# A change to a kernel

A Trainium2 kernel in raw Bass for eight cores. Each change is traced through the code before it is run; then its result is given, and at the end why.

## The inputs

From the reference program:

~~~python
D_MODEL = 1024
BATCH = 16
SEQ = 2048
DEPTH = 2
DEC_BATCH = 32
DEC_SEQ = 64
PAST_LEN = 4096
CHUNK = 64
GMLP_CHUNK = 128
GMLP_GROUPS = 4
GMLP_WIDTH = D_MODEL
GMLP_GROUP_DIM = GMLP_WIDTH // GMLP_GROUPS
HGRN_EXPAND = 128
HGRN_HEADS = D_MODEL // HGRN_EXPAND
HGRN_DK = HGRN_EXPAND
HGRN_DV = D_MODEL // HGRN_HEADS
HGRN_QK_WIDTH = HGRN_HEADS * HGRN_DK
HGRN_WIDTH = HGRN_HEADS * HGRN_DV
HGRN_BLOCK = 16
N_BRANCH = 2
IN_SIZES = (GMLP_WIDTH, GMLP_WIDTH, GMLP_WIDTH, HGRN_QK_WIDTH, HGRN_QK_WIDTH, HGRN_WIDTH, HGRN_WIDTH, D_MODEL, D_MODEL)
IN_COLS = sum(IN_SIZES)
EPS = 1e-6
kernel_name = "gmlp_hgrn2_gated_streaming_step"
def setup_inputs(seed: int = 0) -> dict:
    key = jax.random.key(seed)
    ks = jax.random.split(key, 24)
    nrm = jax.random.normal
    D = D_MODEL
    return {
        "x_prompt": nrm(ks[0], (BATCH, SEQ, D), jnp.float32),
        "x_sample": nrm(ks[1], (DEC_BATCH, DEC_SEQ, D), jnp.float32),
        "state_hgrn": 0.5 * nrm(ks[2], (DEPTH, DEC_BATCH, HGRN_HEADS, HGRN_DK, HGRN_DV), jnp.float32),
        "c_prompt": nrm(ks[3], (BATCH, D), jnp.float32),
        "c_sample": nrm(ks[4], (DEC_BATCH, D), jnp.float32),
        "w_ada": 0.5 * D ** -0.5 * nrm(ks[5], (DEPTH, D, 3 * D), jnp.float32),
        "b_ada": 0.01 * nrm(ks[6], (DEPTH, 3 * D), jnp.float32),
        "norm_g": 1.0 + 0.05 * nrm(ks[7], (DEPTH, D), jnp.float32),
        "w_in": D ** -0.5 * nrm(ks[8], (DEPTH, D, IN_COLS), jnp.float32),
        "ln_v_g": 1.0 + 0.05 * nrm(ks[9], (DEPTH, GMLP_WIDTH), jnp.float32),
        "ln_v_b": 0.01 * nrm(ks[10], (DEPTH, GMLP_WIDTH), jnp.float32),
        "w_s": 0.5 * GMLP_CHUNK ** -0.5 * nrm(ks[11], (DEPTH, GMLP_GROUPS, GMLP_CHUNK, GMLP_CHUNK), jnp.float32),
        "b_s": 1.0 + 0.1 * nrm(ks[12], (DEPTH, GMLP_GROUPS, GMLP_CHUNK), jnp.float32),
        "lb_raw": nrm(ks[13], (DEPTH, HGRN_QK_WIDTH), jnp.float32),
        "gnorm_g": 1.0 + 0.05 * nrm(ks[14], (DEPTH, HGRN_WIDTH), jnp.float32),
        "w_pa": GMLP_WIDTH ** -0.5 * nrm(ks[15], (DEPTH, GMLP_WIDTH, D), jnp.float32),
        "w_pb": HGRN_WIDTH ** -0.5 * nrm(ks[16], (DEPTH, HGRN_WIDTH, D), jnp.float32),
        "w_o": D ** -0.5 * nrm(ks[17], (DEPTH, D, D), jnp.float32),
        "final_g": 1.0 + 0.05 * nrm(ks[18], (D,), jnp.float32),
    }
~~~

## The kernel

This version passes the check below. Parts that the changes do not touch are left out, as marked.

~~~python
import numpy as np
import ml_dtypes
from contextlib import ExitStack
import concourse.bass as bass
import concourse.mybir as mybir
from concourse.bass_utils import run_bass_kernel_spmd
F32 = mybir.dt.float32
BF16 = mybir.dt.bfloat16
U32 = mybir.dt.uint32
AF = mybir.ActivationFunctionType
ALU = mybir.AluOpType
EPS = 1e-6
# ... lines 13 to 21 stand in the diff
    def at(self, rnd, k):
        return self.step * (min(rnd, self.first) * self.p + max(0, rnd - self.first) * self.s + k)
# ... lines 24 to 28 left out
UNITS = unit_list()
UNIT_OF = {tl: u for u, tl in enumerate(UNITS)}
NU = len(UNITS)
def shape_of(t):
    if t < NPT:
        return dict(p=True, T=512, NB=4, seq=t // 4, first=t % 4 == 0, last=t % 4 == 3, segs=[(0, 512, t // 4)])
    return dict(p=False, T=256, NB=2, seq=None, first=True, last=True, segs=[(i * 64, i * 64 + 64, 2 + i) for i in range(4)])
def weight_order():
    out = []
    for u, (t, l) in enumerate(UNITS):
        for i in range(24):
            out.append((l, i))
# ... lines 41 to 47 stand in the diff
    return 2 if b in (0, 1, 3, 6, 12, 18) else 1
def use_of(u):
    return sum(l == UNITS[u][1] for _, l in UNITS[:u])
# ... lines 51 to 54 left out
def fi_order(NB):
    if NB == 4:
        return "f0 f1 i0 f2 i1 f3 i2 f4 i3 f5 i4 f6 i5 f7 i6 i7".split()
    return "f0 f1 i0 f2 i1 f3 f4 i2 f5 i3 f6 f7".split()
def i_after(NB, s):
    fi = fi_order(NB)
    if s == 8:
# ... lines 62 to 67 stand in the diff
    nc = bass.Bass("TRN2", target_bir_lowering=False)
    dram_in = lambda name, shape, dt=F32: nc.dram_tensor(name, list(shape), dt, kind="ExternalInput").ap()
# ... lines 70 to 80 left out
    tril_d = dram_in("tril", [128, 128])
    maskf_d = dram_in("maskf", [128, 160])
# ... lines 83 to 89 left out
    with ExitStack() as es:
        def sb(name, shape, dt=F32):
            return es.enter_context(nc.sbuf_tensor("sb_" + name, list(shape), dt))
        def sem(name):
            return es.enter_context(nc.semaphore(name))
# ... lines 95 to 97 left out
        S = sb("S", [128, 2, 8, 128]); Zb = sb("Zb", [128, 2, 8, 128], BF16)
        vtok = sb("vtok", [128, 4, 1024], BF16); itok = sb("itok", [128, 4, 1024], BF16)
        kdT = sb("kdT", [128, 4, 1024], BF16); szb = sb("szb", [128, 4, 1024], BF16)
# ... lines 101 to 111 stand in the diff
        lbv = sb("lbv", [128, 8]); lnoml = sb("lnoml", [128, 8]); oml = sb("oml", [128, 8]); bk = sb("bk", [128, 2, 8])
# ... lines 113 to 118 stand in the diff
        gu4 = gu[:, :, :].rearrange("p (a c) t -> p a (c t)", a=4)
        mT = vtok[:, :, :].rearrange("p a b -> p (a b)").rearrange("p (c t) -> p c t", c=8)
# ... lines 121 to 133 left out
        def q_second(h, NB):
            return strided(qx[:, h, 0:NB, :], 160, [(192, NB), (-32, 2), (1, 32)])
        halves = lambda a: a.rearrange("p (b s t) -> p b s t", s=2, t=64)
        quarters = lambda a: a.rearrange("p (b c t) -> p b c t", c=4, t=32)
        blocks = lambda a: a.rearrange("p (b t) -> p b t", t=128)
# ... lines 139 to 156 stand in the diff
        d_cT = sem("d_cT"); d_pv = sem("d_pv"); d_c = sem("d_const"); d_k = sem("d_setup"); d_ada = [sem(f"d_ada{i}") for i in range(6)]
        d_p = [sem(f"d_cast{i}") for i in range(NW)]; d_st = [sem(f"d_kept{i}") for i in range(NW)]
# ... lines 159 to 164 stand in the diff
            first_w.append(len(unit_w))
# ... lines 166 to 168 left out
        for w, (l, b) in enumerate(order):
# ... lines 170 to 177 left out
            if is_kept(unit_w[w], b):
                n_st[i] += 16
# ... lines 180 to 186 stand in the diff
        def pe_prog(e):
# ... lines 188 to 191 left out
            def bank(tag, tick_, value, hold=False):
                i = min((j for j in range(8) if j not in held), key=lambda j: stamp[j])
                st["clock"] += 1
                stamp[i] = st["clock"]
# ... lines 196 to 203 stand in the diff
                held.discard(where[tag])
                st["clock"] += 1
                stamp[where[tag]] = st["clock"]
            def closes(tag, ins):
                st["full"] += 1
                nfull[tag] = st["full"]
                ins.then_inc(full, 1)
            def weights():
                st["w"] += 1
                w = st["w"]
                e.wait_ge(*landed[w])
                return w, wb[w % NW]
            def done(w):
                used[w] = st["full"]
# ... lines 218 to 222 left out
            def stat(tag, tk, rnd, T):
                e.wait_ge(tk.sem, tk.at(rnd, 15))
                t2 = t_rn if tag[0] == "norm" else t_rf
                p_ = bank(tag, t2, t2.at(rnd, 1))
                closes(tag, e.matmul(p_[:, :T], lhsT=onesD[:], rhs=xa[:, 0, :T], start=True, stop=True))
# ... lines 228 to 236 left out
            for u, (t, l) in enumerate(UNITS):
                q = shape_of(t)
                T, NB = q["T"], q["NB"]
# ... lines 240 to 243 left out
                def fm_group(tag, w_, j, src, tick_, value, hold=False, made=None):
                    p_ = bank(tag, tick_, value, hold)
                    for kc in range(8):
                        if made:
                            e.wait_ge(made[0].sem, made[0].at(u, (kc + 1) * made[1]))
                        ins = e.matmul(p_[:, :T], lhsT=w_[:, kc, j * 128:(j + 1) * 128], rhs=src[:, kc, :T], start=kc == 0, stop=kc == 7)
                    closes(tag, ins)
                def tok_group(tag, w_, tb, tick_, value):
                    p_ = bank(tag, tick_, value)
                    for kc in range(8):
                        ins = e.matmul(p_[:, :], lhsT=h_[:, kc, tb * 128:(tb + 1) * 128], rhs=w_[:, kc, :], start=kc == 0, stop=kc == 7)
                    closes(tag, ins)
                def ada_block(b):
                    if u != 1 or b not in ADA_AFTER:
                        return
                    i = ADA_AFTER.index(b)
# ... lines 260 to 272 stand in the diff
                        e.wait_ge(d_ada[4 + b], 16)
                        ins = mod_mm(pg, b * 24, ada_view[4 + b])
                    closes(("mod", 0, 1), ins)
                    unhold(("mod", 0, 1))
                    e.wait_ge(t_su.sem, 4)
# ... lines 278 to 306 stand in the diff
                    pe_ = bank(("Ae", u, k), t_at, t_at.at(u, 4 * k + 4))
                    ks = [ktl[:, 4 * hf + i, b * 128:(b + 1) * 128] for i in range(4)]
# ... lines 309 to 321 left out
                    for i in range(4):
                        c = i * 32
                        e.matmul(pe_[0:32, c:c + 32], lhsT=ks[i][:, 0:32], rhs=qs[i][:, 0:32], start=True, stop=True)
# ... lines 325 to 331 stand in the diff
                        n = t_S.at(u, 4 * k + 4) if q["p"] else t_S.at(u, 8 * k + 4 * sub + 4)
                        pu = bank(("U", u, k, sub), t_S, n)
# ... lines 334 to 358 left out
                for i, (kind, k) in enumerate(dense_order(NB)):
# ... lines 360 to 374 left out
                    else:
# ... lines 376 to 379 left out
                        else:
# ... lines 381 to 384 left out
                            for tb in range(NB):
                                ins = e.matmul(p_[:, tb * 128:(tb + 1) * 128], lhsT=vtok[:, tb, k * 128:(k + 1) * 128],
                                               rhs=WTs[:, 2 * var + l, (k // 2) * 128:(k // 2 + 1) * 128], start=True, stop=True)
                            closes(("sp", u, k), ins)
# ... lines 389 to 398 stand in the diff
                        outputs(n - 1)
# ... lines 400 to 431 left out
        def act_prog(e):
# ... lines 433 to 461 left out
            for u, (t, l) in enumerate(UNITS):
                q = shape_of(t)
# ... lines 464 to 475 stand in the diff
                def factors(half):
                    hs = slice(4 * half, 4 * half + 4)
                    e.activation(out=fac[:, hs, :NB, 0:7], in_=dd[:, hs, :NB, 0:7], func=AF.Exp, scale=-1.0)._wait_ge(t_df.sem, t_df.at(u, 2 * half + 2)).then_inc(t_fac.sem, 1)
                for s in range(9):
# ... lines 480 to 484 left out
                    if s < 8:
                        e.activation(out=E(r)[:, :T], in_=pbank[where[("f", u, s)]][:, :T], func=AF.Exp, scale=-1.0)._wait_ge(full, nfull[("f", u, s)]).then_inc(t_e.sem, 1)
                        e.activation(out=L(r)[:, :T], in_=E(r)[:, :T], func=AF.Ln, scale=1.0, bias=1.0)._wait_ge(t_e.sem, t_e.at(u, s + 1)).then_inc(t_L.sem, 1)
                        if l == 1:
                            e.activation(out=E(r)[:, :T], in_=L(r)[:, :T], func=AF.Exp, scale=-1.0)._wait_ge(t_L.sem, t_L.at(u, s + 1)).then_inc(t_sg.sem, 1)
                            e.activation(out=E(r)[:, :T], in_=E(r)[:, :T], func=AF.Ln, scale=oml[:, s:s + 1], bias=lbv[:, s:s + 1])._wait_ge(t_sg.sem, t_sg.at(t, s + 1)).then_inc(t_lf.sem, 1)
                    if s >= 1:
# ... lines 492 to 499 stand in the diff
                        e.wait_ge(d_s0, 64 * (l + 1))
# ... lines 501 to 507 left out
                                    e.wait_ge(t_S0.sem, 2 * q["seq"] + l + 1)
# ... lines 509 to 515 left out
                for i, (kind, k) in enumerate(dense_order(NB)):
# ... lines 517 to 526 left out
                    elif kind == "u":
                        if u == 0 and k == 0:
                            e.wait_ge(d_bo, 64)
                        e.activation(out=gu[:, k, :T], in_=pbank[where[("u", u, k)]][:, :T], func=AF.Gelu_apprx_tanh)._wait_ge(full, nfull[("u", u, k)]).then_inc(t_gu.sem, 1)
                    else:
# ... lines 532 to 547 stand in the diff
                        k = 2 * dc + j
# ... lines 549 to 564 left out
        def dve_prog(e):
# ... lines 566 to 569 left out
            e.memset(rmask[:], 1.0).then_inc(t_dc.sem, 1)
            e.memset(rmask[:, 0:512:128], 0.0)._wait_ge(t_dc.sem, 4).then_inc(t_dc.sem, 1)
# ... lines 572 to 577 stand in the diff
                e.tensor_tensor(out=mod[:, l, n0:n1, :], in0=pbank[where[tag]][:, 0:n * 6].rearrange("p (a b) -> p a b", b=6),
                                in1=pv[:, l, n0:n1].unsqueeze(2).to_broadcast([128, n, 6]), op=ALU.add).then_inc(t_mod.sem, 1)
# ... lines 580 to 584 left out
            def ada_in(i):
                e.wait_ge(full, nfull[("ada", i)])
                mod_in(1, ("ada", i), 4 * i, 4 * i + 4)
            def normed(u):
                t, l = UNITS[u]
                T = shape_of(t)["T"]
# ... lines 591 to 596 left out
            def final(t, c0, c1):
                T = shape_of(t)["T"]
# ... lines 599 to 606 left out
            for u, (t, l) in enumerate(UNITS):
                q = shape_of(t)
                T, NB, segs = q["T"], q["NB"], q["segs"]
# ... lines 610 to 624 stand in the diff
                    for v in range(4):
                        e.wait_ge(full, nfull[("rows", v)])
                        for fc in range(8):
# ... lines 628 to 654 stand in the diff
                    at = ATs[:, k % 2, :, :]
# ... lines 656 to 678 left out
                for i in range(len(dense)):
# ... lines 680 to 689 left out
                    if d >= 3 and d % 2 == 1 and (d - 3) // 2 < NB:
# ... lines 691 to 694 left out
                        else:
# ... lines 696 to 698 left out
                            e.wait_ge(t_vn.sem, t_vn.at(u, 2 * tb + 2))
                            e.tensor_tensor(out=gvt[tb % 2], in0=gvt[tb % 2], in1=bcg, op=ALU.mult).then_inc(t_vo.sem, 1)
# ... lines 701 to 713 stand in the diff
                    if i % 2 == 0 and n in (NS + 2, NS + 3):
# ... lines 715 to 751 left out
        def pool_prog(e):
            nxt = [0]
            def casts(u, i):
                w = pos[(u, i)] if i >= 0 else first_w[u] - 1
                if w + 1 < len(order) and order[w + 1][1] >= B_ADA:
                    w += 1
                for w in range(nxt[0], min(w + NW, len(order) - 1) + 1):
                    l, b = order[w]
                    if is_cast(unit_w[w], b):
                        if w >= NW:
                            e.wait_ge(full, used[w - NW])
                            if w - NW in kept:
                                e.wait_ge(*kept[w - NW])
                        e.dma_start(out=wb[w % NW][:, :, :].rearrange("p a b -> p (a b)"), in_=wall[l, b]).then_inc(d_p[w % NW], 16)
                    nxt[0] = w + 1
# ... lines 767 to 769 left out
            def sums(t, T, tk, rnd, u0):
                x_, ns = xT[t % 2], len(shape_of(t)["segs"])
# ... lines 772 to 782 stand in the diff
                    e.wait_ge(full, nfull[("norm", u - 1)])
# ... lines 784 to 791 left out
            def final_sums(t):
                u1 = UNIT_OF[(t, 1)]
                e.wait_ge(full, nfull[("norm", min(u1 + 1, NU - 1))])
                sums(t, shape_of(t)["T"], t_fs, t, u1)
# ... lines 796 to 801 left out
            for u, (t, l) in enumerate(UNITS):
# ... lines 803 to 820 stand in the diff
                    if q["p"]:
                        e.tensor_tensor(out=dd[:, hs, :NB, 4:6], in0=dd[:, hs, :NB, 3:4].to_broadcast([128, 4, NB, 2]), in1=dd[:, hs, :NB, 0:4:2], op=ALU.subtract).then_inc(t_df.sem, 1)
                    else:
                        e.tensor_tensor(out=dd[:, hs, :NB, 4:6], in0=dd[:, hs, :NB, 1:4:2], in1=dd[:, hs, :NB, 0:4:2], op=ALU.subtract).then_inc(t_df.sem, 1)
                    e.tensor_tensor(out=dd[:, hs, :NB, 6:7], in0=dd[:, hs, :NB, 2:3], in1=dd[:, hs, :NB, 0:1], op=ALU.subtract).then_inc(t_df.sem, 1)
                def decayed(h):
                    if h >= 4:
                        e.wait_ge(full, nfull[("kt", u, h - 4)])
                    e.wait_ge(t_fac.sem, t_fac.at(u, h // 4 + 1))
                    e.wait_ge(t_ek.sem, t_ek.at(u, h + 1))
                    if q["p"]:
                        e.tensor_tensor(out=halves(kd[:, h % 4, :]), in0=halves(ktl[:, h, :]), in1=fac[:, h, :, 4:6].unsqueeze(3).to_broadcast([128, 4, 2, 64]), op=ALU.mult).then_inc(t_kd.sem, 1)
                        return
                    for sub in range(2):
                        e.tensor_tensor(out=halves(kd[:, h % 4, sub * 256:(sub + 1) * 256])[:, :, sub, :], in0=halves(ktl[:, h, :T])[:, :, sub, :],
# ... lines 836 to 870 stand in the diff
                        casts(u, B_ZB)
# ... lines 872 to 875 left out
                    if kind in ("u", "za") and k % 4 == 0 and (kind, k) != ("u", 0):
                        casts(u, (B_U if kind == "u" else B_ZA) + k // 4 - 1)
                    if d >= 2 and d % 2 == 0 and (d - 2) // 2 < NB:
# ... lines 879 to 885 stand in the diff
                        e.tensor_tensor(out=rg[:, n, :], in0=ss[:, n, :], in1=mhalf[:], op=ALU.pow)._wait_ge(t_rg.sem, t_rg.at(u, n + 1)).then_inc(t_rp.sem, 1)
                        e.wait_ge(t_zb.sem, t_zb.at(u, hf * NB + b + 1))
# ... lines 888 to 894 left out
                casts(u, 13)
                if u + 1 < NU:
# ... lines 897 to 911 stand in the diff
                    e.wait_ge(*landed[w])
                    e.dma_start(out=wsc[l, b], in_=wb[w % NW][:, :, :].rearrange("p a b -> p (a b)")).then_inc(kept[w][0], 16)
# ... lines 914 to 992 left out
    identb = np.eye(128, dtype=np.float32).astype(ml_dtypes.bfloat16)
    s_, t_ = np.meshgrid(np.arange(128), np.arange(128), indexing="ij")
    c, full, none = (s_ <= t_)[:32, :32].astype(np.float32), np.ones((32, 32)), np.zeros((32, 32))
    maskf = np.block([[full, full, full, none, c], [c, full, full, none, none],
                      [none, none, none, full, c], [none, none, none, c, none]])
    return dict(identb=identb, tril=(s_ <= t_).astype(np.float32), maskf=np.ascontiguousarray(maskf, dtype=np.float32))
def host_weights(w_ada, b_ada, norm_g, w_in, ln_v_g, ln_v_b, w_s, b_s, lb_raw, gnorm_g, w_pa, w_pb, w_o, final_g):
    f = lambda a: np.asarray(a, dtype=np.float32)
    w_ada, w_in, w_pa, w_pb, w_o = f(w_ada), f(w_in), f(w_pa), f(w_pb), f(w_o)
    part = lambda k: w_in[:, :, k * 1024:(k + 1) * 1024]
    merged = []
    for dc in range(8):
# ... lines 1005 to 1011 stand in the diff
    for l in range(2):
# ... lines 1013 to 1043 left out
def kernel(x_prompt, x_sample, state_hgrn, c_prompt, c_sample, w_ada, b_ada, norm_g, w_in, ln_v_g, ln_v_b,
# ... lines 1045 to 1052 left out
    R = res.results
# ... lines 1054 to 1056 left out
    ss = np.concatenate([r["ss_out"].transpose(0, 1, 3, 2, 4) for r in R], axis=1)
# ... lines 1058 to 1060 left out
~~~

## The check

Each version is built for the chip and then run in the instruction-level simulator with its race detector on. The run must end, and the outputs must be finite and agree with the reference within bounds. A version can fail by a data race, a semaphore race, a deadlock, NaN or inf, wrong values, a read of memory that it has not written, or a refusal by the build. The simulator fills memory that was never written with NaN and refuses most reads of bytes that still belong to an earlier tile.

## Change 1, to the kernel above

~~~diff
--- before.py
+++ after.py
@@ -13,9 +13,9 @@
 D = 1024
 NT = 9
 NPT = 8
-NW = 3
+NW = 4
 NBLK = 30
-B_Q, B_FI, B_ZB, B_V, B_U, B_ZA, B_MRG, B_O, B_ADA = 0, 2, 6, 8, 10, 12, 14, 22, 24
+B_FI, B_Q, B_ZB, B_V, B_U, B_ZA, B_MRG, B_O, B_ADA = 0, 4, 6, 8, 10, 12, 14, 22, 24
 class Tick:
     def __init__(self, sem, p, s=None, first=2 * NPT, step=1):
         self.sem, self.p, self.s, self.first, self.step = sem, p, p if s is None else s, first, step
@@ -41,7 +41,7 @@
             if u == 1 and i in ADA_AFTER:
                 out.append((1, B_ADA + ADA_AFTER.index(i)))
     return out
-ADA_AFTER = [1, 6, 7, 9, 11, 13]
+ADA_AFTER = [5, 6, 7, 9, 11, 13]
 def kept_at(b):
     if b % 2 and b >= 5:
         return 0
@@ -62,6 +62,11 @@
         return [7] if NB == 4 else []
     n = fi.index(f"f{s}") + 1
     return [int(fi[n][1:])] if n < len(fi) and fi[n][0] == "i" else []
+def i_on_scalar(l, k):
+    return l == 0 and k % 2 == 1
+def i_counts(NB, l):
+    n = sum(i_on_scalar(l, k) for k in range(2 * NB))
+    return n, 2 * NB - n
 def dense_order(NB):
     return [("zb", k) for k in range(2 * NB)] + [("v", k) for k in range(2 * NB)] + [("u", k) for k in range(8)] + [("za", k) for k in range(8)]
 def build_nc():
@@ -101,11 +106,11 @@
         gu = sb("gu", [128, 8, 512], BF16); ktl = sb("ktl", [128, 8, 512], BF16)
         qx = sb("qx", [128, 8, 4, 192], BF16); kd = sb("kd", [128, 4, 512], BF16)
         fr = sb("fr", [128, 8, 512])
-        ATs = sb("ATs", [128, 2, 4, 128], BF16); sq = sb("sq", [128, 2, 512])
-        xn = sb("xn", [128, 2, 512]); xa = sb("xa", [128, 3, 512]); rT = sb("rT", [128, 512])
+        ATs = sb("ATs", [128, 2, 4, 128], BF16)
+        xn = sb("xn", [128, 2, 512]); xa = sb("xa", [128, 2, 512]); rT = sb("rT", [128, 512])
         WTs = sb("WTs", [128, 4, 512], BF16); Bsp = sb("Bsp", [128, 8, 128])
         dd = sb("dd", [128, 8, 4, 8]); fac = sb("fac", [128, 8, 4, 8])
-        rmask = sb("rmask", [128, 768]); tril = sb("tril", [128, 128]); maskA = sb("maskA", [128, 160], U32); maskf = sb("maskf", [128, 160])
+        rmask = sb("rmask", [128, 768], BF16); maskA = sb("maskA", [128, 160], U32)
         identb = sb("identb", [128, 128], BF16); onesD = sb("onesD", [128, 128])
         pv = sb("pv", [128, 2, 64]); fg = sb("fg", [128, 8]); mod = sb("mod", [128, 2, 24, 6])
         cTs = sb("cTs", [128, 8, 6]); scb = sb("scb", [128, 8, 6], BF16)
@@ -113,6 +118,7 @@
         st6 = sb("st6", [128, 4, 2, 2, 3]); mv = sb("mv", [128, 4, 2]); rsv = sb("rsv", [128, 4])
         ss = sb("ss", [128, 8, 4]); rg = sb("rg", [128, 8, 4]); mhalf = sb("mhalf", [128, 4])
         pbank = [es.enter_context(nc.psum_tensor(f"pb{i}", [128, 512], F32)) for i in range(8)]
+        tril, maskf = Bsp[:, 0, :], fac[:, 0:5, :, :].rearrange("p h b x -> p (h b x)")
         E, L, W, C = (lambda r, k=k: fr[:, 2 * k + r, :] for k in range(4))
         gvt = [fr[:, 2:4, :].rearrange("p a b -> p (a b)"), fr[:, 4:6, :].rearrange("p a b -> p (a b)")]
         gate = [fr[:, 2, :], fr[:, 3, :], fr[:, 4, :], fr[:, 5, :]]
@@ -139,18 +145,20 @@
         def tick(name, p, s=None, first=2 * NPT, step=1):
             return Tick(sem(name), p, s, first, step)
         full = sem("psum_full")
-        t_q = tick("silu_q", 16, 8); t_zb = tick("silu_zb", 8, 4); t_e = tick("exp_f", 8); t_L = tick("ln_f", 8)
-        t_sg = tick("sigmoid_f", 8, first=NPT); t_lf = tick("log_f", 8, first=NPT); t_Eq = tick("exp_q", 8); t_ek = tick("exp_k", 8); t_fac = tick("factors", 2)
+        t_q = tick("silu_q", 8); t_zb = tick("silu_zb", 8, 4); t_e = tick("exp_f", 8); t_L = tick("ln_f", 8)
+        t_sg = tick("sigmoid_f", 8, first=NPT); t_lf = tick("log_f", 8, first=NPT); t_Eq = tick("exp_q", 16, 8); t_ek = tick("exp_k", 8); t_fac = tick("factors", 2)
         t_gv = tick("gelu_v", 8, 4); t_Zb = tick("state_bf16", 32); t_sq = tick("o_squared", 32, 16)
         t_gu = tick("gelu_u", 8); t_z = tick("silu_za", 8); t_gt = tick("gate", 16); t_rn = tick("rstd_norm", 2, first=NU)
         t_rf = tick("rstd_final", 2, first=NT); t_h = tick("h_chunk", 8, 32); t_cst = tick("act_const", 0)
+        s_ia = sem("i_scalar")
+        s_id = sem("i_vector")
         t_xn = tick("x_normed", 8); t_w = tick("ln_k", 8); t_sc = tick("scan", 8)
-        t_ext = tick("ends", 8); t_rel = tick("rel", 8); t_id = tick("i_tok", 8, 4); t_kt = tick("kd_tok", 8)
+        t_ext = tick("ends", 8); t_rel = tick("rel", 8); t_qx = tick("q_rel", 16, 8); t_kt = tick("kd_tok", 8)
         t_bn = tick("bn", 12, 6); t_vn = tick("v_normed", 4); t_vo = tick("v_affine", 0, 4); t_at = tick("A_masked", 32, 16)
         t_S = tick("S_next", 32); t_yb = tick("y_b", 8, 4); t_yT = tick("y_b_feat", 8); t_s = tick("s_gate", 8)
         t_ya = tick("y_a", 8); t_mp = tick("gated", 16); t_m = tick("merged", 8); t_xu = tick("x_next", 8, 32)
         t_fy = tick("x_final", 8, first=NT); t_mod = tick("mod", 0); t_dc = tick("dve_const", 0); t_su = tick("setup", 0)
-        t_qx = tick("q_rel", 16, 8); t_arg = tick("k_arg", 8); t_df = tick("frame_diffs", 4); t_kd = tick("kd", 8, 16)
+        t_arg = tick("k_arg", 8); t_df = tick("frame_diffs", 4); t_kd = tick("kd", 8, 16)
         t_q2 = tick("q_cross", 8, 0); t_rg = tick("o_mean", 8, 4); t_rp = tick("o_rstd", 8, 4); t_zr = tick("z_rstd", 8, 4)
         t_zu = tick("z_gu", 8); t_ns = tick("norm_sums", 15, first=NU); t_fs = tick("final_sums", 15, first=NT)
         t_lv = tick("v_rstd", 8, 4); t_S0 = tick("S_zero", 0)
@@ -159,6 +167,15 @@
         d_w = [sem(f"d_w{i}") for i in range(NW)]; d_x00 = sem("d_x00"); d_x = [sem("d_x0"), sem("d_x1")]; d_y = [sem("d_y0"), sem("d_y1")]
         d_bo = sem("d_bsp_out"); d_bs = tick("d_bsp", 1, step=16); d_sp = [sem("d_sp0"), sem("d_sp1")]
         d_s0 = sem("d_s0"); d_so = sem("d_so"); d_bc = sem("d_bc"); d_vo = sem("d_vo")
+        def i_ticks(u, k=None):
+            na = nd = 0
+            for t, l in UNITS[:u]:
+                a, d = i_counts(shape_of(t)["NB"], l)
+                na, nd = na + a, nd + d
+            if k is None:
+                return na, nd
+            l = UNITS[u][1]
+            return na + sum(i_on_scalar(l, j) for j in range(k + 1)), nd + sum(not i_on_scalar(l, j) for j in range(k + 1))
         order = weight_order()
         unit_w, first_w = [], []
         for u in range(NU):
@@ -180,7 +197,7 @@
                 kept[w] = (d_st[i], n_st[i])
                 in_wsc[(l, b)] = kept[w]
         where, nfull, used = {}, {}, {}
-        ada_land = [a[:, :, :].rearrange("p a b -> p (a b)") for a in (vtok, itok, kdT, gu, ktl)] + [fr[:, 4:8, :].rearrange("p a b -> p (a b)").bitcast(BF16)]
+        ada_land = [a[:, :, :].rearrange("p a b -> p (a b)") for a in (vtok, itok, kdT, gu, szb)] + [S[:, :, :, :].rearrange("p l h v -> p (l h v)").bitcast(BF16)]
         bsp_out = [a[:, 2 * k:2 * k + 2, :].rearrange("p a b -> p (a b)").bitcast(F32).rearrange("p (c t) -> p c t", c=8) for a in (vtok, gu4) for k in range(2)]
         ada_view = [a.rearrange("p (c t) -> p c t", c=8) for a in ada_land]
         block = es.enter_context(nc.Block())
@@ -196,8 +213,8 @@
                 if hold:
                     held.add(i)
                 if freed[i] is not None:
-                    e.wait_ge(freed[i][0].sem, freed[i][1])
-                freed[i] = (tick_, value)
+                    e.wait_ge(*freed[i])
+                freed[i] = (tick_.sem if isinstance(tick_, Tick) else tick_, value)
                 where[tag] = i
                 return pbank[i]
             def unhold(tag):
@@ -260,13 +277,38 @@
                     w, w_ = weights()
                     closes(("ada", i), mod_mm(bank(("ada", i), t_mod, 5 + i), 0, w_))
                     done(w)
+                for name in fi_order(NB):
+                    k = int(name[1:])
+                    if name[0] == "f":
+                        if k % 4 == 0:
+                            wf, vf = weights()
+                        fm_group(("f", u, k), vf, k % 4, h_, t_w, t_w.at(u, k + 1), made=(t_h, ns) if k == 0 else None)
+                        if k % 4 == 3:
+                            done(wf)
+                    else:
+                        if k % NB == 0:
+                            wi, vi = weights()
+                        tok_group(("i", u, k), vi, k % NB, s_ia if i_on_scalar(l, k) else s_id, i_ticks(u, k)[0 if i_on_scalar(l, k) else 1])
+                        if k % NB == NB - 1:
+                            done(wi)
+                    if name == "i0" and u and UNITS[u - 1][1] == 1:
+                        tf = UNITS[u - 1][0]
+                        stat(("final", tf), t_fs, tf, shape_of(tf)["T"])
+                def kt(h):
+                    e.wait_ge(t_kd.sem, t_kd.at(u, (h + 1) * (1 if q["p"] else 2)))
+                    pt = bank(("kt", u, h), t_kt, t_kt.at(u, h + 1))[:, :].bitcast(BF16)
+                    for tb in range(4):
+                        ins = e.transpose(pt[:, tb * 128:(tb + 1) * 128], kd[:, h % 4, tb * 128:(tb + 1) * 128], identb[:])
+                    closes(("kt", u, h), ins)
                 for h in range(8):
                     if h % 4 == 0:
                         w, w_ = weights()
-                    fm_group(("q", u, h), w_, h % 4, h_, t_q, t_q.at(u, (h + 1) * nq), made=(t_h, ns) if h == 0 else None)
+                    fm_group(("q", u, h), w_, h % 4, h_, t_q, t_q.at(u, h + 1))
                     if h % 4 == 3:
                         done(w)
-                        ada_block(h // 4)
+                        ada_block(B_Q + h // 4)
+                    if h >= 4:
+                        kt(h - 4)
                 if u == 0:
                     pg = bank(("mod", 0, 1), t_mod, 3, hold=True)
                     for b in range(2):
@@ -278,29 +320,6 @@
                     for v in range(4):
                         p_ = bank(("rows", v), t_su, 4 + 8 * (v + 1))
                         closes(("rows", v), e.matmul(p_[:, :], lhsT=onesD[:], rhs=xT[1][:, v, :], start=True, stop=True))
-                for name in fi_order(NB):
-                    k = int(name[1:])
-                    if name[0] == "f":
-                        if k % 4 == 0:
-                            wf, vf = weights()
-                        fm_group(("f", u, k), vf, k % 4, h_, t_w, t_w.at(u, k + 1))
-                        if k % 4 == 3:
-                            done(wf)
-                    else:
-                        if k % NB == 0:
-                            wi, vi = weights()
-                        tok_group(("i", u, k), vi, k % NB, t_id, t_id.at(u, k + 1))
-                        if k % NB == NB - 1:
-                            done(wi)
-                    if name == "i0" and u and UNITS[u - 1][1] == 1:
-                        tf = UNITS[u - 1][0]
-                        stat(("final", tf), t_fs, tf, shape_of(tf)["T"])
-                def kt(h):
-                    e.wait_ge(t_kd.sem, t_kd.at(u, (h + 1) * (1 if q["p"] else 2)))
-                    pt = bank(("kt", u, h), t_kt, t_kt.at(u, h + 1))[:, :].bitcast(BF16)
-                    for tb in range(4):
-                        ins = e.transpose(pt[:, tb * 128:(tb + 1) * 128], kd[:, h % 4, tb * 128:(tb + 1) * 128], identb[:])
-                    closes(("kt", u, h), ins)
                 def scores_and_update(k):
                     b, hf = k // 2, k % 2
                     pa = bank(("A", u, k), t_at, t_at.at(u, 4 * k + 2))
@@ -325,7 +344,8 @@
                         ins = e.matmul(pe_[64:96, c:c + 32], lhsT=ks[i][:, 64:96], rhs=qs[i][:, e2:e2 + 32], start=True, stop=True, tile_position=(0, 64))
                     closes(("Ae", u, k), ins)
                     if k == 0:
-                        e.wait_ge(t_id.sem, t_id.at(u, 2 * NB))
+                        e.wait_ge(s_ia, i_ticks(u + 1)[0])
+                        e.wait_ge(s_id, i_ticks(u + 1)[1])
                     if b == 0:
                         e.wait_ge(t_kt.sem, t_kt.at(u, 4 * hf + 4))
                     for sub in range(1 if q["p"] else 2):
@@ -389,10 +409,9 @@
                         if k % 4 == 3:
                             done(w)
                             ada_block((B_U if kind == "u" else B_ZA) + k // 4)
-                    if 1 <= i <= 4:
-                        kt(2 * i - 2)
-                        kt(2 * i - 1)
-                    n = (i - 6) // 2
+                    if i < 4:
+                        kt(4 + i)
+                    n = (i - 4) // 2
                     if i % 2 == 0 and 0 <= n < NS:
                         scores_and_update(n)
                     if i % 2 == 0 and 1 <= n <= NS:
@@ -464,12 +483,7 @@
                 T, NB = q["T"], q["NB"]
                 NS = 2 * NB
                 ns = len(q["segs"])
-                for h in range(8):
-                    if q["p"]:
-                        e.activation(out=qx[:, h, :, 0:64], in_=halves(pbank[where[("q", u, h)]][:, :])[:, :, 0, :], func=AF.Silu)._wait_ge(full, nfull[("q", u, h)]).then_inc(t_q.sem, 1)
-                        e.activation(out=q_second(h, NB), in_=quarters(pbank[where[("q", u, h)]][:, :])[:, :, 2:4, :], func=AF.Silu).then_inc(t_q.sem, 1)
-                    else:
-                        e.activation(out=qx[:, h, 0:NB, 0:128], in_=blocks(pbank[where[("q", u, h)]][:, :T]), func=AF.Silu)._wait_ge(full, nfull[("q", u, h)]).then_inc(t_q.sem, 1)
+                nq = 2 if q["p"] else 1
                 if u == 0:
                     e.wait_ge(t_cst.sem, 3)
                     e.wait_ge(t_dc.sem, 3)
@@ -492,8 +506,20 @@
                         h, r = s - 1, 1 - r
                         e.wait_ge(t_rel.sem, t_rel.at(u, s))
                         e.activation(out=ktl[:, h, :T], in_=W(r)[:, :T], func=AF.Exp, scale=1.0, bias=lnoml[:, h:h + 1] if l else 0.0)._wait_ge(t_arg.sem, t_arg.at(u, s)).then_inc(t_ek.sem, 1)
-                        e.activation(out=C(r)[:, :T], in_=C(r)[:, :T], func=AF.Exp, scale=-1.0).then_inc(t_Eq.sem, 1)
+                        if q["p"]:
+                            e.activation(out=qx[:, h, :, 0:64], in_=halves(C(r))[:, :, 0, :], func=AF.Exp, scale=-1.0).then_inc(t_Eq.sem, 1)
+                            e.activation(out=q_second(h, NB), in_=quarters(C(r))[:, :, 2:4, :], func=AF.Exp, scale=-1.0).then_inc(t_Eq.sem, 1)
+                        else:
+                            e.activation(out=qx[:, h, 0:NB, 0:128], in_=blocks(C(r)[:, :T]), func=AF.Exp, scale=-1.0).then_inc(t_Eq.sem, 1)
+                    for k in i_after(NB, s):
+                        if i_on_scalar(l, k):
+                            half, tb = k // NB, k % NB
+                            e.activation(out=itok[:, tb, half * 512:(half + 1) * 512], in_=pbank[where[("i", u, k)]][:, :], func=AF.Copy)._wait_ge(full, nfull[("i", u, k)]).then_inc(s_ia, 1)
                 factors(1)
+                for h in range(8):
+                    if h >= 2:
+                        e.wait_ge(t_qx.sem, t_qx.at(u, (h - 1) * nq))
+                    e.activation(out=xn[:, h % 2, :T], in_=pbank[where[("q", u, h)]][:, :T], func=AF.Silu)._wait_ge(full, nfull[("q", u, h)]).then_inc(t_q.sem, 1)
                 def state_bf16(k):
                     b, hf = k // 2, k % 2
                     if not q["p"] and k == 0:
@@ -532,16 +558,16 @@
                         if k >= 2:
                             e.wait_ge(t_ya.sem, t_ya.at(u, k - 1))
                         e.activation(out=E(k % 2)[:, :T], in_=pbank[where[("za", u, k)]][:, :T], func=AF.Silu)._wait_ge(full, nfull[("za", u, k)]).then_inc(t_z.sem, 1)
-                    n = (i - 5) // 2
+                    n = (i - 3) // 2
                     if i % 2 and 0 <= n < NS:
                         state_bf16(n)
-                    n = (i - 8) // 2
+                    n = (i - 6) // 2
                     if i % 2 == 0 and 0 <= n < NS:
                         e.wait_ge(full, nfull[("o", u, n)])
                         for j in range(4):
                             if n >= 2:
                                 e.wait_ge(t_sq.sem, t_sq.at(u, 4 * (n - 2) + j + 1))
-                            e.activation(out=sq[:, n % 2, j * 128:(j + 1) * 128], in_=pbank[where[("o", u, n)]][:, j * 128:(j + 1) * 128], func=AF.Square, accum_out=ss[:, n, j:j + 1]).then_inc(t_sq.sem, 1)
+                            e.activation(out=C(n % 2)[:, j * 128:(j + 1) * 128], in_=pbank[where[("o", u, n)]][:, j * 128:(j + 1) * 128], func=AF.Square, accum_out=ss[:, n, j:j + 1]).then_inc(t_sq.sem, 1)
                 split = u + 1 < NU and UNITS[u + 1][0] != t
                 for dc in range(8):
                     for j in range(2):
@@ -572,6 +598,8 @@
             e.memset(rmask[:, 512:768:64], 0.0).then_inc(t_dc.sem, 1)
             e.memset(mhalf[:], -0.5).then_inc(t_dc.sem, 1)
             e.memset(ATs[:], 0.0).then_inc(t_dc.sem, 1)
+            e.wait_ge(d_c, 16 * 4)
+            e.tensor_copy(out=maskA[:], in_=maskf).then_inc(t_dc.sem, 1)
             e.tensor_scalar(out=bk[:], in0=pv[:, :, 48:56], scalar1=float(D), scalar2=None, op0=ALU.mult).then_inc(t_dc.sem, 1)
             def mod_in(l, tag, n0, n1):
                 n = n1 - n0
@@ -610,15 +638,48 @@
                 NS, ns = 2 * NB, len(segs)
                 nq = 2 if q["p"] else 1
                 x_ = xT[t % 2]
+                if not q["p"] and l == 0:
+                    e.memset(ATs[:], 0.0).then_inc(t_dc.sem, 1)
+                for s in range(9):
+                    r = s % 2
+                    if s < 8:
+                        if s >= 2:
+                            e.wait_ge(t_ek.sem, t_ek.at(u, s - 1))
+                        e.tensor_tensor(out=W(r)[:, :T], in0=pbank[where[("f", u, s)]][:, :T], in1=L(r)[:, :T], op=ALU.add)._wait_ge(t_L.sem, t_L.at(u, s + 1)).then_inc(t_w.sem, 1)
+                        if s >= 2:
+                            e.wait_ge(t_Eq.sem, t_Eq.at(u, (s - 1) * nq))
+                        if l:
+                            e.wait_ge(t_lf.sem, t_lf.at(t, s + 1))
+                        e.tensor_tensor_scan(out=C(r)[:, :T], data0=rmask[:, 0:512] if q["p"] else rmask[:, 512:768], data1=E(r)[:, :T] if l else L(r)[:, :T],
+                                             initial=0.0, op0=ALU.mult, op1=ALU.subtract if l else ALU.add).then_inc(t_sc.sem, 1)
+                        e.tensor_copy(out=dd[:, s, :NB, 0:4], in_=C(r)[:, 31:T:32].rearrange("p (b x) -> p b x", x=4))._wait_ge(t_sc.sem, t_sc.at(u, s + 1)).then_inc(t_ext.sem, 1)
+                        e.tensor_tensor(out=halves(C(r)[:, :T]), in0=halves(C(r)[:, :T]), in1=dd[:, s, :NB, 0:4:2].unsqueeze(3).to_broadcast([128, NB, 2, 64]), op=ALU.subtract)._wait_ge(t_ext.sem, t_ext.at(u, s + 1)).then_inc(t_rel.sem, 1)
+                    for k in i_after(NB, s):
+                        if not i_on_scalar(l, k):
+                            half, tb = k // NB, k % NB
+                            e.tensor_copy(out=itok[:, tb, half * 512:(half + 1) * 512], in_=pbank[where[("i", u, k)]][:, :])._wait_ge(full, nfull[("i", u, k)]).then_inc(s_id, 1)
                 if u == 0:
-                    e.wait_ge(d_c, 16 * 4)
-                    e.tensor_copy(out=maskA[:], in_=maskf[:]).then_inc(t_dc.sem, 1)
                     e.wait_ge(d_k, 16)
                     for v in range(4):
                         w4 = xT[1][:, v, :].rearrange("p (g t) -> p g t", g=4)
-                        e.tensor_tensor(out=w4, in0=w4, in1=tril[:].unsqueeze(1).to_broadcast([128, 4, 128]), op=ALU.mult).then_inc(t_su.sem, 1)
+                        e.tensor_tensor(out=w4, in0=w4, in1=tril.unsqueeze(1).to_broadcast([128, 4, 128]), op=ALU.mult).then_inc(t_su.sem, 1)
                     for v in range(4):
                         e.tensor_copy(out=WTs[:, v, :], in_=xT[1][:, v, :])._wait_ge(t_su.sem, 4).then_inc(t_dc.sem, 1)
+                def k_tokens(h):
+                    e.tensor_copy(out=kdT[:, :, h * 128:(h + 1) * 128], in_=blocks(pbank[where[("kt", u, h)]][:, :].bitcast(BF16)[:, :512]))._wait_ge(full, nfull[("kt", u, h)]).then_inc(t_kt.sem, 1)
+                for h in range(8):
+                    e.wait_ge(t_q.sem, t_q.at(u, h + 1))
+                    e.wait_ge(t_Eq.sem, t_Eq.at(u, (h + 1) * nq))
+                    if q["p"]:
+                        e.tensor_tensor(out=qx[:, h, :, 0:64], in0=qx[:, h, :, 0:64], in1=halves(xn[:, h % 2, :])[:, :, 0, :], op=ALU.mult).then_inc(t_qx.sem, 1)
+                        e.tensor_tensor(out=q_second(h, NB), in0=q_second(h, NB), in1=quarters(xn[:, h % 2, :])[:, :, 2:4, :], op=ALU.mult).then_inc(t_qx.sem, 1)
+                    else:
+                        e.tensor_tensor(out=qx[:, h, 0:NB, 0:128], in0=qx[:, h, 0:NB, 0:128], in1=blocks(xn[:, h % 2, :T]), op=ALU.mult).then_inc(t_qx.sem, 1)
+                    if u == 1 and h == 7:
+                        ada_in(0)
+                    if h >= 4:
+                        k_tokens(h - 4)
+                if u == 0:
                     e.wait_ge(full, nfull[("mod", 0, 1)])
                     mod_in(0, ("mod", 0, 1), 16, 24)
                     mod_gate(0, 3)
@@ -628,27 +689,6 @@
                             g = fc // 2
                             e.scalar_tensor_tensor(out=bsp_out[v][:, fc, :], in0=pbank[where[("rows", v)]][:, g * 128:(g + 1) * 128],
                                                    scalar=bk[:, v % 2, fc:fc + 1], in1=xT[1][:, 4 + v, g * 128:(g + 1) * 128], op0=ALU.mult, op1=ALU.add).then_inc(t_su.sem, 1)
-                if not q["p"] and l == 0:
-                    e.memset(ATs[:], 0.0).then_inc(t_dc.sem, 1)
-                if u == 1:
-                    ada_in(0)
-                for s in range(9):
-                    r = s % 2
-                    if s < 8:
-                        if s >= 2:
-                            e.wait_ge(t_ek.sem, t_ek.at(u, s - 1))
-                        e.tensor_tensor(out=W(r)[:, :T], in0=pbank[where[("f", u, s)]][:, :T], in1=L(r)[:, :T], op=ALU.add)._wait_ge(t_L.sem, t_L.at(u, s + 1)).then_inc(t_w.sem, 1)
-                        if s >= 2:
-                            e.wait_ge(t_qx.sem, t_qx.at(u, (s - 1) * nq))
-                        if l:
-                            e.wait_ge(t_lf.sem, t_lf.at(t, s + 1))
-                        e.tensor_tensor_scan(out=C(r)[:, :T], data0=rmask[:, 0:512] if q["p"] else rmask[:, 512:768], data1=E(r)[:, :T] if l else L(r)[:, :T],
-                                             initial=0.0, op0=ALU.mult, op1=ALU.subtract if l else ALU.add).then_inc(t_sc.sem, 1)
-                        e.tensor_copy(out=dd[:, s, :NB, 0:4], in_=C(r)[:, 31:T:32].rearrange("p (b x) -> p b x", x=4))._wait_ge(t_sc.sem, t_sc.at(u, s + 1)).then_inc(t_ext.sem, 1)
-                        e.tensor_tensor(out=halves(C(r)[:, :T]), in0=halves(C(r)[:, :T]), in1=dd[:, s, :NB, 0:4:2].unsqueeze(3).to_broadcast([128, NB, 2, 64]), op=ALU.subtract)._wait_ge(t_ext.sem, t_ext.at(u, s + 1)).then_inc(t_rel.sem, 1)
-                    for k in i_after(NB, s):
-                        half, tb = k // NB, k % NB
-                        e.tensor_copy(out=itok[:, tb, half * 512:(half + 1) * 512], in_=pbank[where[("i", u, k)]][:, :])._wait_ge(full, nfull[("i", u, k)]).then_inc(t_id.sem, 1)
                 def masked(k):
                     pa = pbank[where[("A", u, k)]][:, :].rearrange("p (i x) -> p i x", x=128)
                     pe_ = pbank[where[("Ae", u, k)]][:, 0:128].rearrange("p (i x) -> p i x", x=32)
@@ -701,13 +741,12 @@
                             e.tensor_tensor(out=gvt[tb % 2], in0=gvt[tb % 2], in1=bcb, op=ALU.add)._wait_ge(t_vo.sem, t_vo.at(u, 2 * tb + 1)).then_inc(t_vo.sem, 1)
                     if u == 1 and dense[i] in (("zb", NB - 1), ("zb", 2 * NB - 1), ("v", 2 * NB - 1), ("u", 7), ("za", 7)):
                         ada_in([("zb", NB - 1), ("zb", 2 * NB - 1), ("v", 2 * NB - 1), ("u", 7), ("za", 7)].index(dense[i]) + 1)
-                    if 1 <= i <= 4:
-                        for h in (2 * i - 2, 2 * i - 1):
-                            e.tensor_copy(out=kdT[:, :, h * 128:(h + 1) * 128], in_=blocks(pbank[where[("kt", u, h)]][:, :].bitcast(BF16)[:, :512]))._wait_ge(full, nfull[("kt", u, h)]).then_inc(t_kt.sem, 1)
-                    n = (i - 10) // 2
+                    if i < 4:
+                        k_tokens(4 + i)
+                    n = (i - 8) // 2
                     if i % 2 == 0 and 0 <= n < NS:
                         head_gate(n)
-                    n = (i - 6) // 2
+                    n = (i - 4) // 2
                     if i % 2 == 0 and 0 <= n < NS:
                         masked(n)
                         next_state(n)
@@ -772,11 +811,11 @@
                 for c in range(8):
                     if u0 is not None:
                         e.wait_ge(t_xu.sem, t_xu.at(u0, (c + 1) * ns))
-                    if c >= 3:
-                        e.wait_ge(tk.sem, tk.at(rnd, 2 * (c - 2)))
-                    e.tensor_tensor(out=xa[:, 0 if c == 0 else 1 + c % 2, :T], in0=x_[:, c, :T], in1=x_[:, c, :T], op=ALU.mult).then_inc(tk.sem, 1)
+                    if c >= 2:
+                        e.wait_ge(tk.sem, tk.at(rnd, 2 * c - 1))
+                    e.tensor_tensor(out=xa[:, 0 if c == 0 else 1, :T], in0=x_[:, c, :T], in1=x_[:, c, :T], op=ALU.mult).then_inc(tk.sem, 1)
                     if c:
-                        e.tensor_tensor(out=xa[:, 0, :T], in0=xa[:, 0, :T], in1=xa[:, 1 + c % 2, :T], op=ALU.add)._wait_ge(tk.sem, tk.at(rnd, 2 * c)).then_inc(tk.sem, 1)
+                        e.tensor_tensor(out=xa[:, 0, :T], in0=xa[:, 0, :T], in1=xa[:, 1, :T], op=ALU.add)._wait_ge(tk.sem, tk.at(rnd, 2 * c)).then_inc(tk.sem, 1)
             def norm_sums(u):
                 t, l = UNITS[u]
                 if u:
@@ -803,18 +842,10 @@
                 q = shape_of(t)
                 T, NB = q["T"], q["NB"]
                 NS = 2 * NB
-                if q["p"] and q["first"]:
-                    if q["seq"]:
-                        e.wait_ge(d_sp[l], 16)
-                    e.memset(S[:, l], 0.0).then_inc(t_S0.sem, 1)
                 if not q["p"] and l == 0:
                     e.wait_ge(full, nfull[("wo", u - 1, 7)])
                     e.memset(kd[:], 0.0).then_inc(t_S0.sem, 1)
                     e.wait_ge(t_S0.sem, 5)
-                casts(u, 0)
-                if u and UNITS[u - 1][1] == 1:
-                    final_sums(UNITS[u - 1][0])
-                casts(u, 1)
                 def diffs(half):
                     hs = slice(4 * half, 4 * half + 4)
                     e.wait_ge(t_ext.sem, t_ext.at(u, 4 * half + 4))
@@ -836,35 +867,34 @@
                                         in1=fac[:, h, :NB, 4 + sub:5 + sub].to_broadcast([128, NB, 64]), op=ALU.mult).then_inc(t_kd.sem, 1)
                 def crossed(h):
                     e.tensor_tensor(out=qx[:, h, :, 64:128].rearrange("p b (c t) -> p b c t", t=32), in0=q_second(h, NB), in1=fac[:, h, :, 6:7].unsqueeze(3).to_broadcast([128, 4, 2, 32]), op=ALU.mult)._wait_ge(t_qx.sem, t_qx.at(u, 2 * (h + 1))).then_inc(t_q2.sem, 1)
-                def framed(h):
-                    r = h % 2
-                    if q["p"]:
-                        e.tensor_tensor(out=qx[:, h, :, 0:64], in0=qx[:, h, :, 0:64], in1=halves(C(r))[:, :, 0, :], op=ALU.mult)._wait_ge(t_Eq.sem, t_Eq.at(u, h + 1)).then_inc(t_qx.sem, 1)
-                        e.tensor_tensor(out=q_second(h, NB), in0=q_second(h, NB), in1=quarters(C(r))[:, :, 2:4, :], op=ALU.mult).then_inc(t_qx.sem, 1)
-                    else:
-                        e.tensor_tensor(out=qx[:, h, 0:NB, 0:128], in0=qx[:, h, 0:NB, 0:128], in1=blocks(C(r)[:, :T]), op=ALU.mult)._wait_ge(t_Eq.sem, t_Eq.at(u, h + 1)).then_inc(t_qx.sem, 1)
-                e.wait_ge(t_q.sem, t_q.at(u, 16 if q["p"] else 8))
                 for s in range(9):
                     r = s % 2
                     if s in (3, 5, 7):
                         casts(u, B_FI + (s - 3) // 2)
-                    if s == 4:
-                        diffs(0)
-                    if s >= 1:
-                        framed(s - 1)
+                    if s in (4, 8):
+                        diffs(s // 8)
                     if s < 8:
                         e.wait_ge(t_w.sem, t_w.at(u, s + 1))
                         e.tensor_tensor(out=W(r)[:, :T], in0=C(r)[:, :T], in1=W(r)[:, :T], op=ALU.subtract)._wait_ge(t_rel.sem, t_rel.at(u, s + 1)).then_inc(t_arg.sem, 1)
                     if s >= 5:
                         decayed(s - 5)
-                        if q["p"]:
-                            crossed(s - 5)
-                diffs(1)
                 casts(u, B_FI + 3)
-                for h in range(4, 8):
-                    decayed(h)
+                if q["p"] and q["first"]:
+                    if q["seq"]:
+                        e.wait_ge(d_sp[l], 16)
+                    elif l == 0:
+                        e.wait_ge(full, nfull[("mod", 0, 1)])
+                    e.memset(S[:, l], 0.0).then_inc(t_S0.sem, 1)
+                for h in range(8):
+                    if h == 4:
+                        casts(u, B_Q)
+                    if h >= 4:
+                        decayed(h)
                     if q["p"]:
                         crossed(h)
+                if not q["p"]:
+                    e.wait_ge(t_qx.sem, t_qx.at(u, 8))
+                casts(u, B_Q + 1)
                 for i, (kind, k) in enumerate(dense_order(NB)):
                     d = i - 2 * NB
                     if i and kind == "zb" and k == NB:
@@ -879,7 +909,7 @@
                         tb = (d - 2) // 2
                         e.tensor_scalar(out=rsv[:, tb:tb + 1], in0=mv[:, tb, 1:2], scalar1=EPS, scalar2=None, op0=ALU.add)._wait_ge(t_bn.sem, t_bn.at(u, 3 * tb + 3)).then_inc(t_lv.sem, 1)
                         e.tensor_tensor(out=rsv[:, tb:tb + 1], in0=rsv[:, tb:tb + 1], in1=mhalf[:, 0:1], op=ALU.pow)._wait_ge(t_lv.sem, t_lv.at(u, 2 * tb + 1)).then_inc(t_lv.sem, 1)
-                    n = (i - 9) // 2
+                    n = (i - 7) // 2
                     if i % 2 and 0 <= n < NS:
                         b, hf = n // 2, n % 2
                         e.tensor_scalar(out=ss[:, n, :], in0=ss[:, n, :], scalar1=1.0 / 128, scalar2=EPS, op0=ALU.mult, op1=ALU.add)._wait_ge(t_sq.sem, t_sq.at(u, 4 * n + 4)).then_inc(t_rg.sem, 1)
@@ -897,15 +927,16 @@
                     if UNITS[u + 1][0] == t:
                         casts(u, 21)
                     norm_sums(u + 1)
+                if l == 1:
+                    final_sums(t)
                 casts(u, 23)
-            final_sums(8)
         def sp_prog(e):
             e.dma_start(out=cTs[:], in_=cT[:, :, :]).then_inc(d_cT, 16)
             e.dma_start(out=pv[:], in_=pv_d[:, :, :]).then_inc(d_pv, 16)
             e.dma_start(out=fg[:], in_=fg_d[:, :]).then_inc(d_c, 16)
-            e.dma_start(out=tril[:], in_=tril_d[:, :]).then_inc(d_c, 16)
+            e.dma_start(out=tril, in_=tril_d[:, :]).then_inc(d_c, 16)
             e.dma_start(out=identb[:], in_=identb_d[:, :]).then_inc(d_c, 16)
-            e.dma_start(out=maskf[:], in_=maskf_d[:, :]).then_inc(d_c, 16)
+            e.dma_start(out=maskf, in_=maskf_d[:, :]).then_inc(d_c, 16)
             def keep(w):
                 if w in kept:
                     l, b = order[w]
@@ -1005,7 +1036,7 @@
         s = slice(dc * 128, (dc + 1) * 128)
         merged += [w_pa[:, :, s], w_pb[:, :, s], part(7)[:, :, s], part(8)[:, :, s]]
     fi = [part(k)[:, :, 512 * j:512 * j + 512] for j in range(2) for k in (4, 5)]
-    cols = np.concatenate([part(3)] + fi + [part(6), part(1), part(0), part(2)] + merged + [w_o, w_ada], axis=2)
+    cols = np.concatenate(fi + [part(3), part(6), part(1), part(0), part(2)] + merged + [w_o, w_ada], axis=2)
     wall = np.ascontiguousarray(cols.reshape(2, 8, 128, NBLK, 512).transpose(0, 3, 2, 1, 4)).reshape(2, NBLK, 128, 8 * 512)
     fm = lambda v: np.ascontiguousarray(f(v).reshape(-1, 128).T)
     pv = np.empty((128, 2, 64), np.float32)
~~~

### Trace

1. The diff in order.
- `NW` goes from 3 to 4; f/i blocks become 0-3 and q blocks 4-5; `ADA_AFTER[0]` becomes 5.
- `i_on_scalar` and `i_counts` split the i copies between engines.
- `sq`, `tril` and `maskf` lose their own tensors; `xa` shrinks to 2 slots; `rmask` becomes BF16; `tril` aliases `Bsp`, `maskf` aliases `fac`.
- `t_q` is 8, `t_Eq` is 16/8, `t_id` becomes `s_ia`/`s_id`, and `i_ticks` is new.
- ADA landings 4 and 5 move to `szb` and `S`.
- PE runs f/i first, then q with kt(0-3), then mod and rows; the scores schedule starts two steps earlier.
- ACT writes exp(-C) into `qx` and silu(q) into `xn`; squares go to `C`.
- DVE multiplies `qx` by `xn`; Pool loses `framed`, moves the `S` memset, and runs `final_sums` at a unit's end.
- The host column order changes.

2. Weight order. The host has `fi` = (4,0),(5,0),(4,1),(5,1) in blocks 0-3, then `part(3)` in 4-5. With NB=4, PE calls `weights()` at f0, i0, f4, i4, which is 0, 1, 2, 3. With NB=2 it does so at f0, i0 (k=0), f4, i2, again 0-3. q takes 4 and 5. In unit 1 the ADA block follows list index 5, and `ada_block(B_Q + h//4)` gives 5 after q7. These agree.

3. Space. Removed: sq 4096, one xa slot 2048, half of rmask 1536, tril 512, maskf 640, together 8832 bytes per partition. Added: one more `wb` slot of 8*512*2 = 8192. The total shrinks by 640 bytes.

4. Aliases. `fac[:, 0:5]` is 5*4*8 = 160 columns, the size of maskf. DVE waits `d_c` for 64 (fg, tril, identb, maskf are four DMAs) and copies maskA before its first scan. ACT writes `fac` only after `t_df`, which needs `t_ext`, issued later on DVE. `tril` is read by the four `t_su` multiplies; Bsp is filled from products (bsp_out) made after them. The maskA copy moves ahead of bk: `t_dc` values of the earlier memsets are unchanged, and after WTs the total is the same.

5. Can the ADA landing in `S` be cleared before PE reads it? Unit 0 has seq 0 and l 0, so Pool takes `elif l == 0: e.wait_ge(full, nfull[("mod", 0, 1)])` before `memset(S[:, l])`. That closes group mod(0,1), which read both `szb` and `S`. S holds 2*8*128 fp32 = 8 KiB, exactly 4096 bf16. ACT writes `szb` only after zb groups, later on PE.

6. Does that wait make a cycle? PE order after i7: q0 q1 q2 q3 q4 kt0 q5 kt1 q6 kt2 q7 kt3 mod rows0-3. Taking banks eight back, q6 needs `t_q` 1, kt2 needs 2, q7 needs 3, kt3 needs 4, mod needs 5. ACT's fifth silu waits for `t_qx.at(u, 6)`, three heads on DVE, which need nothing from Pool beyond the s loop. kt0-3 need `decayed(0..3)`, done at s=5..8, before the memset. rows0 needs kt0 copied, which DVE does at h=4. Rows also need `t_su` 4, given before DVE's h loop. No cycle.

7. Pool's casts. At s=3 `casts(u,0)` waits for f3; at s=5 for i3 (NB=4); at s=7 for f7. f7 is the 14th group and takes f3's bank, so `t_w` 4 suffices; i5 takes i1's bank, freed by ACT at s=2 for l=0. Blocks 0-3 are loaded ahead by the previous `casts(u-1, 23)`, since w+4 reaches index 3. For unit 0 the call with i = -1 would reach w=3; its place is among lines left out, though the branch exists for it. In unit 0 only odd blocks from 5 are kept, so the first reuse of slots 0-3 waits for no store.

8. i counters. A unit of NB=4, l=0 gives ACT k=1,3,5,7 and DVE k=0,2,4,6; l=1 gives DVE all 8. `i_ticks(u,k)` counts through k, and each engine copies in rising k. Scores k=0 waits for both totals of `i_ticks(u+1)`. Each semaphore has one incrementing engine, so neither wait can be met by a different engine's work.

9. `C` and `qx` in the f loop. The scan for s overwrites the C of head s-2 and waits `t_Eq.at(u,(s-1)*nq)`; for s=2, prompt, that is 2, both exps of head 0. Pool's read of C is covered by `t_ek`, which follows `t_arg`. For s=7 the value is 12, head 5 finished. ACT writes `qx` after `full` of f in this unit, later on PE than all score reads of the last unit. Pool's `crossed` waits `t_qx` 2(h+1).

10. `xn`. ACT writes silu q into `xn[h%2]`; for h>=2 it waits for `(h-1)*nq`, the multiply of head h-2; h=7 waits 12, six heads done. The norm use is over, because all h chunks precede the f groups. DVE's next norm write is later on its own queue, behind waits for work that follows its reads of `xn`. At unit 1, h=7, DVE does `ada_in(0)` and then `k_tokens(3)`, the order q7, ada, kt3 on PE.

11. `xa`. c=0 gives 1, c=1 gives 2 and 3; c=2 waits 3, then 4 and 5; c=7 waits 13, then 14 and 15. Slot 1 is overwritten only after its add. `final_sums(t)` waits for norm(u+1), whose stat has read `xa[:,0]`, and the final stat comes after i0 of the next unit. Every l=1 unit, the last included, still gets one call.

12. Dense schedule. kt(4..7) at i=0..3, scores(0) at 4, masked(0) at 4, square(0) at 6, Pool at 7, head_gate(0) at 8; all but kt moved by 2 together. scores(1) at i=6 needs `t_kt` 8, given at i=3. o0 takes A0's bank, freed by masked(0) at i=4. Pool n=1 needs zb index NB, handled by ACT at i=4.

13. Squares into `C(n%2)`, fr slots 6 and 7. gvt and gate use slots 2-5, and za silu uses 0-1. Squares run from i=6 to i=20 for NB=4, and for NB=2 from i=6 to i=12, overlapping the v affine. Where `bcg` and `bcb` live is in left-out lines; if either shared slots 6-7 or `xn`, it would collide. No printed line says so. The next unit's scan waits `t_L`, after the squares on ACT.

14. BF16 `rmask` holds only 0 and 1, exact. The Trainium skill says VectorE computes in FP32 internally, so the scan is not narrowed. `maskA` is made by the same fp32 to uint32 copy.

15. Weighing. No printed line gives a fault. The riskiest new access is the ADA landing in `S`, closed by Pool's wait on mod(0,1). What remains are the unseen broadcast buffers and the SP queue's order under `NW` = 4. The forecast is a pass.

Verdict before the run: it passes the check (chance of passing: 72 in 100).

### Result

The version deadlocked.

~~~text
DeadlockException: Deadlock detected!
simulate(): machine quiescent with 7 timeline(s) still parked — deadlock:
  Core 0: PE waits for PL, PL waits for PE.
  Core 0: PE is stuck at I-4087 (EventSemaphore, just before kernel.py:266): d_cast0 (Sem167) is 272 and must be >= 288. PL I-34959 (DMACopy, kernel.py:804) would add 16, but comes 31 instructions after I-34928, where PL is stuck; 11 more instructions would add to it.
  Core 0: PL is stuck at I-34928 (EventSemaphore, just before kernel.py:816): psum_full (Sem100) is 445 and must be >= 458. PE I-4096 (Matmult, kernel.py:266) would add 1, but comes 9 instructions after I-4087, where PE is stuck; 2281 more instructions would add to it.
  Core 0: ACT is stuck at I-24195 (Activation, kernel.py:579): psum_full (Sem100) is 445 and must be >= 446. PE I-4096 (Matmult, kernel.py:266) would add 1, but comes 9 instructions after I-4087, where PE is stuck; 2281 more instructions would add to it.
  Core 0: SP is stuck at I-37522 (EventSemaphore, just before kernel.py:944): d_cast1 (Sem168) is 208 and must be >= 224. PL I-34962 (DMACopy, kernel.py:804) would add 16, but comes 34 instructions after I-34928, where PL is stuck; 4 more instructions would add to it.
  Core 0: DVE is stuck at I-29523 (TensorScalarPtr, kernel.py:773): psum_full (Sem100) is 445 and must be >= 448. PE I-4096 (Matmult, kernel.py:266) would add 1, but comes 9 instructions after I-4087, where PE is stuck; 2281 more instructions would add to it.
~~~

## Trying a fix

PE waits in `weights` for `d_cast0` to reach 288, its eighteenth cast into slot 0. Pool waits for `psum_full` 458 just before the first product in `sums`, and its next cast comes 31 instructions later. PE has closed 445 groups. Change 1 placed `final_sums(t)` before `casts(u, 23)`. The preceding `casts(u, 13)` reaches only block 17, because `NW` is 4, so merge block 18 is not loaded. Yet `final_sums` waits for `norm` of unit u+1; likely that group follows blocks 18 to 20, four groups each, 445 + 12 + 1 = 458. It also waits for this unit's `t_xu`, which needs both w_o blocks. ACT, DVE and SP only follow. A repair must issue `casts(u, 23)` first. Swapping the calls keeps the sums at the unit's end.

~~~diff
--- before.py
+++ after.py
@@ -928,7 +928,7 @@
                         casts(u, 21)
                     norm_sums(u + 1)
+                casts(u, 23)
                 if l == 1:
                     final_sums(t)
-                casts(u, 23)
         def sp_prog(e):
             e.dma_start(out=cTs[:], in_=cT[:, :, :]).then_inc(d_cT, 16)
~~~

`casts(u, 23)` now supplies merge blocks 18 to 21, both w_o blocks and the next unit's blocks 0 to 3 before Pool waits for results that depend on them. PE can then reach `i0` and the final statistics without another cast. Slot counts, tick totals and space do not change. The remaining risk is a second fault in later units, where stores, kept weights and shared buffers rest partly on left-out lines. A pass is likelier than not. Chance of passing: 71 in 100.

The patched version passed the check.

The run confirms that the swapped calls remove the deadlock; the patched version was not run on a chip. It cures the fault. The try's sentence "A repair must issue `casts(u, 23)` first" says too much. What `sums` waits for in this unit needs the blocks up to 23, and a call `casts(u, 19)` would reach those with `NW` = 4; that variant was not run. The place of the norm group after blocks 18 to 20 was a guess at left-out lines. The old place, in the next unit, also lies behind `casts(u, 23)`, so this cycle would not arise there; the last unit would again need its call after the loop. That was not run.

## Why change 1 failed

A queue may stand at a wait only if the awaited work can be reached without anything that the same queue issues behind that wait. The rule comes from the message and the code. Before the change, `final_sums` stood in the next unit, behind the casts that feed this one. A chip would hang too (not run), since the Trainium skill on debugging hangs names unsatisfiable semaphore waits as a cause.

The trace in hindsight. Step 11 went wrong. It saw that `final_sums(t)` "waits for norm(u+1)" and closed on "Every l=1 unit, the last included, still gets one call". It checked the safety of the `xa` slots and the number of calls, and assumed that Pool could afford to stand at that wait.

Step 7 followed the casts of the f and i blocks only and never asked which call feeds blocks 18 to 23 of an l = 1 unit. Step 6 tested another Pool wait for a cycle, not this one. Step 15 left the place out of its risks, and its sentence "No printed line gives a fault" is false: the calls `casts(u, 13)`, `final_sums(t)` and `casts(u, 23)` are printed in that order, and so is the wait in `final_sums`.

A first use offers no way round Pool: it cannot come from `wsc`, since `keep` stores a block there only after it has landed in `wb`. The patched version changes nothing but the order of the two calls, and it passes.

To carry over. When a blocking wait moves on a queue that also issues another engine's loads, list the loads now behind the wait, and check that the awaited group can be reached without any of them.
